# A change to a kernel

A Trainium2 kernel in raw Bass. Each change is traced through the code before it is run; then its result is given, and at the end why.

## The inputs

From the reference program:

~~~python
D_MODEL = 1024
BATCH = 1
SEQ = 256
DEPTH = 2
HEAD_DIM = 64
N_HEADS = D_MODEL // HEAD_DIM
A_HEADS = N_HEADS // 2
B_HEADS = N_HEADS - A_HEADS
B_KV_HEADS = max(1, B_HEADS // 4)
C_HEADS = N_HEADS
C_KV_HEADS = max(1, C_HEADS // 4)
MIX_WIDTH = N_HEADS * HEAD_DIM
A_PATTERNS = ((128, 1), (512, 4), (2048, 16))
A_BLOCK = 64
B_WINDOW = 128
B_BLOCK = 128
C_BLOCK = 128
GRID_W = 64
ROPE_THETA = 10000.0
ROPE_AXIS_DIM = HEAD_DIM // 2
ALIBI_MAX_BIAS = 8.0
RMS_EPS = 1e-6
MOE_GROUPS = 4
MOE_EXPERTS = 8
MOE_TOP_K = 2
MOE_D_FF = D_MODEL // 4
A_W = A_HEADS * HEAD_DIM
B_QW = B_HEADS * HEAD_DIM
B_KVW = B_KV_HEADS * HEAD_DIM
AB_SPLITS = (A_W, 2 * A_W, 3 * A_W, 3 * A_W + B_QW, 3 * A_W + B_QW + B_KVW)
AB_PROJ = 3 * A_W + B_QW + 2 * B_KVW
C_QW = C_HEADS * HEAD_DIM
C_KVW = C_KV_HEADS * HEAD_DIM
C_SPLITS = (C_QW, C_QW + C_KVW)
C_PROJ = C_QW + 2 * C_KVW
N_EVEN = (DEPTH + 1) // 2
N_ODD = DEPTH // 2
kernel_name = 'hybrid_dilated_window_axial_hmoe'
def setup_inputs(seed: int = 0) -> dict:
    key = jax.random.key(seed)
    ks = jax.random.split(key, 21)
    def nrm(k, shape, scale):
        return jax.random.normal(k, shape, jnp.float32) * scale
    def gain(k, shape):
        return 1.0 + 0.02 * jax.random.normal(k, shape, jnp.float32)
    return {
        'x': nrm(ks[0], (BATCH, SEQ, D_MODEL), 1.0),
        'mix_norm': gain(ks[1], (DEPTH, D_MODEL)),
        'ffn_norm': gain(ks[2], (DEPTH, D_MODEL)),
        'ab_w_in': nrm(ks[3], (N_EVEN, D_MODEL, AB_PROJ), D_MODEL ** -0.5),
        'a_q_norm': gain(ks[4], (N_EVEN, HEAD_DIM)),
        'a_k_norm': gain(ks[5], (N_EVEN, HEAD_DIM)),
        'b_q_norm': gain(ks[6], (N_EVEN, HEAD_DIM)),
        'b_k_norm': gain(ks[7], (N_EVEN, HEAD_DIM)),
        'b_sink': nrm(ks[8], (N_EVEN, B_HEADS), 0.5),
        'ab_w_out': nrm(ks[9], (N_EVEN, MIX_WIDTH, D_MODEL), MIX_WIDTH ** -0.5),
        'c_w_in': nrm(ks[10], (N_ODD, D_MODEL, C_PROJ), D_MODEL ** -0.5),
        'c_q_norm': gain(ks[11], (N_ODD, HEAD_DIM)),
        'c_k_norm': gain(ks[12], (N_ODD, HEAD_DIM)),
        'c_w_out': nrm(ks[13], (N_ODD, C_QW, D_MODEL), C_QW ** -0.5),
        'moe_group_w': nrm(ks[14], (DEPTH, D_MODEL, MOE_GROUPS), D_MODEL ** -0.5),
        'moe_group_b': nrm(ks[15], (DEPTH, MOE_GROUPS), 0.01),
        'moe_expert_w': nrm(ks[16], (DEPTH, MOE_GROUPS, D_MODEL, MOE_EXPERTS), D_MODEL ** -0.5),
        'moe_expert_b': nrm(ks[17], (DEPTH, MOE_GROUPS, MOE_EXPERTS), 0.01),
        'moe_w_gate': nrm(ks[18], (DEPTH, MOE_GROUPS, MOE_EXPERTS, D_MODEL, MOE_D_FF), D_MODEL ** -0.5),
        'moe_w_up': nrm(ks[19], (DEPTH, MOE_GROUPS, MOE_EXPERTS, D_MODEL, MOE_D_FF), D_MODEL ** -0.5),
        'moe_w_down': nrm(ks[20], (DEPTH, MOE_GROUPS, MOE_EXPERTS, MOE_D_FF, D_MODEL), MOE_D_FF ** -0.5),
    }
def setup_inputs(seed=0):
    import zlib
    import numpy as np
    out = dict(_drawn_inputs(seed))
    spreads = {}
    factors = {'a_q_norm': 4.461,
     'a_k_norm': 4.843,
     'b_q_norm': 4.103,
     'b_k_norm': 5.337,
     'c_q_norm': 6.049,
     'c_k_norm': 5.5,
     'moe_group_b': 4.681}
    for name, (base, spread) in spreads.items():
        noise = np.random.default_rng([zlib.crc32(name.encode()), seed]).standard_normal(out[name].shape)
        drawn = base * np.exp(spread * noise) if base else spread * noise
        out[name] = jnp.asarray(drawn.astype(out[name].dtype))
    for name, factor in factors.items():
        out[name] = (out[name] * factor).astype(out[name].dtype)
    return out
~~~

## The kernel

This version passes the check below. Parts that the changes do not touch are left out, as marked.

~~~python
from contextlib import ExitStack
import numpy as np
import concourse.bass as bass
from concourse import mybir
ALU = mybir.AluOpType
ACT = mybir.ActivationFunctionType
F32 = mybir.dt.float32
I32 = mybir.dt.int32
U32 = mybir.dt.uint32
AX = mybir.AxisListType.X
P = 128
D = 1024
SEQ = 256
NT = SEQ // P
NC = D // P
HD = 64
HEADS = 16
PAIRS = HEADS // 2
A_HEADS = B_HEADS = 8
GRID_W = 64
EPS = 1e-6
GROUPS, PER_GROUP = 4, 8
EXPERTS = GROUPS * PER_GROUP
DFF = 256
NR = GROUPS + EXPERTS
SLOTS = 32
ROUNDS = SEQ // SLOTS
BATCH = 4
BATCHES = EXPERTS // BATCH
HALF = 512
FAR = 1e30
UNIT = 2048
LOW, HIGH = 19, 4
STREAM = LOW + HIGH
SCRATCH = 1024
STAGE = BATCH
PER_BATCH = 3 * STAGE
PER_ROUND = 3 * EXPERTS
LOOP = 4
WIDE = 64
EXTRA_RING = 16
BEFORE_EXTRA = 4
SLABS = (9, 6)
OUTS = 4
S_GAIN = 0
S_IDENT = S_GAIN + 4 * NC
S_ONES = S_IDENT + P
S_HEADG = S_ONES + P
S_SINK = S_HEADG + 4
S_FIRST = S_SINK + B_HEADS
S_TRI = S_FIRST
S_IOTA = S_TRI + P
S_REV4 = S_IOTA + P
S_BASE = S_REV4 + GROUPS
S_GQ = S_BASE + EXPERTS
S_GK = S_GQ + HD
S_RW = S_GK + HD
S_RB = S_RW + 2 * NC * NR
S_FOUR = S_RB + 2 * NR
S_ALL = S_FOUR + SLOTS
def shape_constants():
    t = np.zeros((P, S_ALL), np.float32)
    t[:, S_IDENT:S_IDENT + P] = np.eye(P)
    t[:, S_TRI:S_TRI + P] = np.triu(np.ones((P, P)), 1)
    t[:, S_ONES:S_ONES + P] = 1.0
    t[:, S_FOUR:S_ALL] = np.tile(np.eye(SLOTS), (P // SLOTS, 1))
    t[:, S_IOTA:S_IOTA + P] = np.arange(1, P + 1)[None]
    t[:, S_REV4:S_REV4 + GROUPS] = np.float32(1.0e37) * np.arange(GROUPS, 0, -1)[None]
    t[:, S_BASE:S_BASE + EXPERTS] = SLOTS * np.arange(EXPERTS)[None] + 1
    return t
# ... lines 71 to 83 left out
def slope(i):
    return np.float32(2.0 ** (-8.0 * (i + 1) / HEADS))
def position_tables():
    q = (np.arange(NT)[None, :, None] * P + np.arange(P)[:, None, None])
    k = np.arange(SEQ)[None, None, :]
    dist = np.abs(q - k)
    count = (dist <= 64).astype(int)
    for window, dil in ((512, 4), (2048, 16)):
        count = count + ((dist % dil == 0) & (dist <= window // 2))
    walls = (np.where(count > 0, -np.log(np.maximum(count, 1)), FAR), np.where(dist <= 128, 0.0, FAR))
    t = [(slope(2 * (h % A_HEADS) + h // A_HEADS) * dist.astype(np.float32) + walls[h // A_HEADS].astype(np.float32))
         for h in range(HEADS)]
    return np.stack(t).astype(np.float32).reshape(HEADS, P, NT * SEQ)
SLAB_PLAN = [
    [("heads", 0, 0, 0), ("keys", 2, 0, 1), ("values", 4, 0, None),
     ("heads", 1, 2, 0), ("keys", 3, 2, 1), ("values", 5, 256, None),
     ("heads", 6, 4, 2), ("shared2", 8, 4, 3), ("heads", 7, 6, 2)],
    [("shared4", 4, 0, "k"), ("values", 5, 0, None),
     ("heads", 0, 0, "q"), ("heads", 1, 2, "q"), ("heads", 2, 4, "q"), ("heads", 3, 6, "q")],
]
def first_unit(layer, part):
    at = 0 if layer == 0 else SLABS[0] + OUTS + PER_ROUND
    return at + {"in": 0, "out": SLABS[layer], "experts": SLABS[layer] + OUTS}[part]
UNITS = first_unit(1, "experts") + PER_ROUND
PARTED = [first_unit(l, "experts") + j for l in range(2) for j in range(STAGE)]
FIRST_PART = UNIT // 4
def place_units():
    free = {s: (-1, None) for s in range(LOW)}
    loads = [-1] + [0] * STREAM
    where = []
    for layer in range(2):
        outs, experts = first_unit(layer, "out"), first_unit(layer, "experts")
        high = {s: (outs - 0.5, "heads") for s in range(LOW, LOW + HIGH)}
        high[STREAM] = (experts - 0.4, "stream")
        for n in range(first_unit(layer, "in"), experts + PER_ROUND):
            may = dict(free)
            if experts <= n < experts + PER_ROUND - LOW:
                may.update(high)
            s = min(may, key=lambda k: (may[k][0], k))
            loads[s] += 2 if may[s][1] in PARTED else 1
            where.append((s, loads[s], may[s][1]))
            seen = experts - 0.5 if outs <= n < experts else n
            (high if s >= LOW else free)[s] = (seen, n)
    return where
WHERE = place_units()
def hybrid_moe_kernel(nc, xT_d, small_d, bias_d, rope_d, ab_in, ab_out, c_in, c_out, gate_d, up_d, down_d, out_d):
    with ExitStack() as ctx:
        def sb(name, shape, dt=F32):
            return ctx.enter_context(nc.sbuf_tensor(name, shape, dt))
        def sem(name):
            return ctx.enter_context(nc.semaphore(name))
        low = [sb(f"ring{i}", [P, UNIT]) for i in range(LOW)]
        shared = sb("shared", [P, HIGH * UNIT])
        xT = sb("xT", [P, NC, SEQ])
        hT = sb("hT", [P, NC, SEQ])
        heads = sb("heads", [P, NC, SEQ])
        desk = sb("desk", [P, 2048])
        small = sb("small", [P, S_ALL])
# ... lines 142 to 165 left out
        banks = ctx.enter_context(nc.psum_tensor("banks", [P, 8, HALF], F32))
        def ring_of(n):
            s = WHERE[n][0]
            if s == STREAM:
                return xT[:, :, :].rearrange("p c t -> p (c t)")
            return low[s][:, :] if s < LOW else shared[:, (s - LOW) * UNIT:(s - LOW + 1) * UNIT]
# ... lines 172 to 183 left out
        VW = 640
# ... lines 185 to 210 left out
        last_scatter = [desk[:, at:at + SEQ] for at in (0, 256, 768, 1280)]
        r_e = desk[:, 1024:1536].rearrange("p (i t e) -> p i t e", i=8, t=NT)
        logit = desk[:, 1536:1536 + NT * NR].rearrange("p (t n) -> p t n", t=NT)
        tokens = hT[:, :, :].rearrange("p c t -> p (c t)").rearrange("p (t n) -> p t n", t=NT)
        gathered = heads[:, 0:4, :].rearrange("p c t -> p (c t)").rearrange("p (c s) -> p c s", c=NC)
        outputs = heads[:, 4:8, :].rearrange("p c t -> p (c t)")
        weighted4 = outputs.rearrange("p (t j n) -> p t j n", t=NT, j=BATCH)
        def bank(i):
            return banks[:, i, :]
        def bank2(i, a):
            return banks[:, i, :].rearrange("p (a b) -> p a b", a=a)
        UP_BANK = [0, 4]
        Y = [6, 7, 5, 1]
        s_gain = sem("gains_loaded")
        s_x = [sem(f"x_loaded{i}") for i in range(4)]
        s_w0 = [sem(f"first_slab_loaded{i}") for i in range(4)]
        s_small = sem("small_inputs_loaded")
        s_unit = [sem(f"unit_loaded{i}") for i in range(STREAM + 1)]
        s_rope = sem("rotations_loaded")
        s_used = sem("units_used")
        s_part = sem("first_parts_used")
        s_warm = sem("warm_up_ready")
        s_prep = sem("pool_prepared")
        s_pchain = sem("pool_chain")
        s_bias = [sem(f"bias_loaded{i}") for i in range(2)]
        s_dve = sem("dve_chain")
        s_h = sem("input_normalised")
        s_sqx = sem("squares_ready")
        s_presum = sem("squares_added")
        s_ms_ps = sem("square_sums_in_psum")
        s_rstd = sem("inverse_rms_ready")
        s_sqh = sem("head_squares")
        s_flat = sem("slab_normalised")
        s_slab = sem("slab_taken")
        s_val = sem("values_taken")
        s_hT_ps = sem("headT_in_psum")
        s_hT = sem("headT_ready")
# ... lines 248 to 284 left out
        class Signals:
            def __init__(self, name):
                self.unit = s_unit if name == "main" else [sem(f"extra_unit{i}") for i in range(EXTRA_RING)]
                self.used = s_used if name == "main" else sem("extra_units_used")
                self.slots = sem(name + "_slots_ready")
# ... lines 290 to 308 left out
        class Main:
            sig, slot = main, slot_main
            def __init__(self, layer):
                self.layer = layer
                self.unit0 = first_unit(layer, "experts")
                self.round = layer
            def index(self, step, place):
                return BATCHES * self.layer + place
            def weights(self, place, stage, j):
                return ring_of(self.unit0 + PER_BATCH * place + STAGE * stage + j)
            def arrived(self, eng, step, place, stage):
                for j in range(STAGE):
                    s, turn, _ = WHERE[self.unit0 + PER_BATCH * place + STAGE * stage + j]
                    eng.wait_ge(s_unit[s], 16 * turn)
            def used(self, step, place, stage):
                return self.unit0 + PER_BATCH * place + STAGE * (stage + 1)
        class Extra:
            sig, slot = extra, slot_extra
            def __init__(self, layer, rnd):
                self.layer = layer
                self.before = (ROUNDS - 1) * layer - 1 + rnd
                self.round = self.before
                self.turns = self.before * (PER_ROUND // EXTRA_RING) + 1
            def index(self, step, place):
                return self.before * BATCHES + 1 + (LOOP * step + place)
            def weights(self, place, stage, j):
                return low[(PER_BATCH * place + STAGE * stage + j) % EXTRA_RING][:, :]
            def arrived(self, eng, step, place, stage):
                for j in range(STAGE):
                    k = PER_BATCH * place + STAGE * stage + j
                    eng.wait_ge(extra.unit[k % EXTRA_RING],
                                16 * (k // EXTRA_RING + 1) + 16 * (LOOP * PER_BATCH // EXTRA_RING) * step + 16 * self.turns)
            def used(self, step, place, stage):
                return (PER_BATCH * place + STAGE * (stage + 1)) + LOOP * PER_BATCH * step + EXTRA_RING * self.turns
        PER_SLOTS = 5
        def after(eng, s, count):
            if not isinstance(count, int) or count > 0:
                eng.wait_ge(s, count)
        def start_signals(eng, per_batch):
            for s, count in per_batch:
                eng.sem_inc(s, count)
        def extra_rounds(eng, layer, one_round, counts):
            eng.wait_ge(s_most, layer + 1)
            most = eng.value_load(most_i[0:1, 0:1], min_val=0, max_val=SEQ)
            with eng.If(most > SLOTS):
# ... lines 354 to 359 left out
                eng.wait_ge(extra.combined, (ROUNDS - 1) * BATCHES * (layer + 1) + 1)
                eng.wait_ge(extra.used, (ROUNDS - 1) * PER_ROUND * (layer + 1) + EXTRA_RING)
                eng.wait_ge(extra.chain, 8 * ((ROUNDS - 1) * BATCHES * (layer + 1) + 1))
            with eng.Else():
                for s, count in counts:
                    eng.sem_inc(s, (ROUNDS - 1) * count)
        def per_round(per_batch):
            return [(s, BATCHES * count) for s, count in per_batch]
        def all_batches(eng, layer, batch, one_round, counts):
            rd = Main(layer)
            for b in range(BATCHES):
                if b == BEFORE_EXTRA:
                    extra_rounds(eng, layer, one_round, counts)
                batch(rd, 0, b)
        def loop_batches(eng, rd, batch):
            with eng.Fori(0, BATCHES // LOOP) as step:
                for place in range(LOOP):
                    batch(rd, step, place)
        def pair_place(layer, i):
            if layer == 1:
                return i // 2, (HD * (i // 2),) * 2
            if i < A_HEADS // 2:
                return i, (2 * HD * i, 2 * HD * i + HD)
            g = (2 * i - A_HEADS) // 4
            return 4 + g, (512 + HD * g,) * 2
        QK_SLAB = [[1, 4, 7, 8], [2, 3, 4, 5]]
        V_SLAB = [[2, 5, 7, 7], [1, 1, 1, 1]]
        SLAB_BANK = [[6, 7, 2, 6, 7, 6, 7, 6, 7], [2, 3, 6, 7, 6, 7]]
        NORM = [[(0, 1), (3, 4), (6, 7), (8,)], [(0,), (2,), (3,), (4,), (5,)]]
        def parts(slab, *which):
            return [("slab", slab, part) for part in which]
        def rows(*pieces):
            return [("project", cp, k) for cp, k in pieces]
        def each(what, *indices):
            return [(what, i, 0) for i in indices]
# ... lines 395 to 433 left out
        LAST_ROWS = (
            each("residual", 3) + rows((3, 0), (3, 1), (3, 2)) + each("turn_prob", 7) + rows((3, 3), (3, 4), (3, 5))
            + each("prob_values", 7) + rows((3, 6)))
        ORDER = [ORDER_0 + LAST_ROWS, ORDER_1 + LAST_ROWS]
        TURNS = [[], []]
# ... lines 439 to 444 left out
        def turns_before(layer, slab):
            return (len(TURNS[0]) if layer else 0) + sum(t[0] < slab for t in TURNS[layer])
        def norm_slabs_before(layer, slab):
            n = sum(k != "values" for k, *_ in SLAB_PLAN[0]) if layer else 0
            return n + sum(k != "values" for k, *_ in SLAB_PLAN[layer][:slab])
        NORMED = [(lay, s) for lay in range(2) for s in range(SLABS[lay]) if SLAB_PLAN[lay][s][0] != "values"]
        def values_before(layer, slab):
            n = sum(k in ("values", "shared2") for k, *_ in SLAB_PLAN[0]) if layer else 0
            return n + sum(k in ("values", "shared2") for k, *_ in SLAB_PLAN[layer][:slab])
        def slab_taken(eng, layer, s):
            if SLAB_PLAN[layer][s][0] == "values":
                eng.wait_ge(s_val, values_before(layer, s) + 1)
            else:
                eng.wait_ge(s_sqh, norm_slabs_before(layer, s) + 1)
        def head_rows(layer, s, k, part):
            which = part if SLAB_PLAN[layer][s][0] == "shared4" else k
            return normed[:, which, :].rearrange("p (t n) -> p t n", t=NT)
        def unnormed(layer, s):
            if layer == 0 and SLAB_PLAN[0][s][0] == "shared2":
                return halves
            buffers = normed if layer == 0 else unturned
            return buffers[:, norm_slabs_before(layer, s) % 2, :].rearrange("p (t n) -> p t n", t=NT)
        TOKEN_BANK = [[2, 3], [0, 4]]
        block = ctx.enter_context(nc.Block())
        @block.sync
        def _(sp):
            w0 = ab_in[0].rearrange("p (c n) -> p c n", c=NC)
            r0 = ring_of(0).rearrange("p (c n) -> p c n", c=NC)
            sp.dma_start(small[:, S_GAIN:S_FIRST], small_d[:, S_GAIN:S_FIRST]).then_inc(s_gain, 16)
            for i in range(4):
                sp.dma_start(r0[:, 2 * i:2 * i + 2, :], w0[:, 2 * i:2 * i + 2, :]).then_inc(s_w0[i], 16)
            def load(n, src):
                s, turn, was = WHERE[n]
                if was == "heads":
                    sp.wait_ge(s_att, PAIRS * (1 if n < first_unit(1, "in") else 2))
                elif was == "stream":
                    sp.wait_ge(s_logit_ps, 1 if n < first_unit(1, "in") else 2)
                elif was is not None:
                    sp.wait_ge(s_used, was + 1)
                sp.dma_start(ring_of(n), src).then_inc(s_unit[s], 16)
            def load_part(n, src, part):
                s, _, was = WHERE[n]
                cols = slice(0, FIRST_PART) if part == 0 else slice(FIRST_PART, UNIT)
                if part == 0:
                    sp.wait_ge(s_part, 1 if n < first_unit(1, "in") else 2)
                else:
                    sp.wait_ge(s_used, was + 1)
                sp.dma_start(ring_of(n)[:, cols], src[:, cols]).then_inc(s_unit[s], 16)
            for layer in range(2):
                if layer:
                    sp.wait_ge(s_used, 1 + max(n for n in range(first_unit(1, "in")) if LOW <= WHERE[n][0] < STREAM))
                    sp.dma_start(rope_all, rope_d[:, :]).then_inc(s_rope, 16)
                for s in range(layer == 0, SLABS[layer]):
                    load(first_unit(layer, "in") + s, (ab_in, c_in)[layer][s])
                    if layer == 0 and s == 2:
                        sp.dma_start(small[:, S_FIRST:S_ALL], small_d[:, S_FIRST:S_ALL]).then_inc(s_small, 16)
                        for u in extra.unit:
                            sp.sem_inc(u, 16)
                for s in range(OUTS):
                    load(first_unit(layer, "out") + s, (ab_out, c_out)[layer][s])
                weights = (gate_d, up_d, down_d)
                def expert_unit(k):
                    return weights[k % PER_BATCH // STAGE][layer, BATCH * (k // PER_BATCH) + k % STAGE]
                def load_round(rd):
                    sp.wait_ge(extra.used, EXTRA_RING * rd.turns)
                    for k in range(PER_ROUND):
                        if k >= EXTRA_RING:
                            sp.wait_ge(extra.used, EXTRA_RING * rd.turns + k - EXTRA_RING + 1)
                        e = BATCH * (k // PER_BATCH) + k % STAGE
                        sp.dma_start(low[k % EXTRA_RING][:, :], weights[k % PER_BATCH // STAGE][layer, e])\
                            .then_inc(extra.unit[k % EXTRA_RING], 16)
                for k in range(PER_ROUND):
                    if k == PER_BATCH * BEFORE_EXTRA:
                        extra_rounds(sp, layer, load_round, [(u, 16 * PER_ROUND // EXTRA_RING) for u in extra.unit])
                    n = first_unit(layer, "experts") + k
                    if WHERE[n][2] in PARTED:
                        if WHERE[n][2] == first_unit(layer, "experts"):
                            for part in range(2):
                                for j in range(STAGE):
# ... lines 524 to 526 left out
            for i in range(4):
                sp.wait_ge((s_fin_a, s_fin_v)[i % 2], i // 2 + 1)
                sp.dma_start(out_d[:, 2 * i:2 * i + 2, :], xT[:, 2 * i:2 * i + 2, :]).then_inc(s_done, 16)
            sp.wait_ge(s_done, 64)
        @block.gpsimd
        def _(pool):
            n = [0]
            def link(ins):
                n[0] += 1
                ins.then_inc(s_pchain, 1)
                pool.wait_ge(s_pchain, n[0])
            pool.wait_ge(s_gain, 16)
            G = nc.gpsimd
# ... lines 540 to 560 left out
        PREP_SINK, PREP_ROUTER, PREP_ROPE = 1, 3, 3 + 2 * NT * 3
        @block.tensor
        def _(pe):
            def slab_weights(layer, s):
                return ring_of(first_unit(layer, "in") + s).rearrange("p (c n) -> p c n", c=NC)
            def slab_arrived(layer, s):
                where, turn, _ = WHERE[first_unit(layer, "in") + s]
                pe.wait_ge(s_unit[where], 16 * turn)
            def open_slab(layer):
                if layer:
# ... lines 571 to 581 left out
            def sums(layer):
                pe.wait_ge(s_presum, layer + 1)
                if layer == 0:
                    pe.wait_ge(s_gain, 16)
                for t in range(NT):
                    ins = pe.matmul(bank(4)[:, t:t + 1], first_sq[:, t * P:(t + 1) * P], ones[:, 0:1],
                                    start=True, stop=True)
                ins.then_inc(s_ms_ps, 1)
            def slab(layer, s, part):
# ... lines 591 to 602 left out
                if part == 3:
                    ins.then_inc(s_used, 1)
            def turn(layer, s, half):
                done = turns_before(layer, s)
                k = norm_slabs_before(layer, s) % 2
# ... lines 608 to 655 left out
            def prob_values(layer, i):
                pe.wait_ge(s_pT, HEADS * layer + 2 * i + 2)
                pe.wait_ge(s_val, values_before(layer, V_SLAB[layer][i // 2] + 1))
                after(pe, s_att, PAIRS * layer + i)
                _, cols = pair_place(layer, i)
                for c in range(NT):
                    for r in range(2):
                        ins = pe.matmul(bank(4)[r * HD:(r + 1) * HD, 0:SEQ], values[:, c, cols[r]:cols[r] + HD],
                                        probT[:, r, c, :], start=(c == 0), stop=(c == NT - 1))
                ins.then_inc(s_pv_ps, 1)
            def residual(layer, cp):
                if cp != 2:
                    return
                pe.wait_ge(s_hT, turns_before(layer, SLABS[layer]))
                if layer == 0:
                    pe.wait_ge(s_x[cp], 16)
                pe.matmul(bank(Y[cp]), ident, xT[:, 2 * cp:2 * cp + 2, :].rearrange("p c t -> p (c t)"),
                          start=True, stop=False, skip_group_check=True)
            def project(layer, cp, k):
                n = first_unit(layer, "out") + k // 2
                if k == 0 and cp != 2:
                    pe.wait_ge(s_res, 3 * layer + (1, 2, 0, 3)[cp])
                pe.wait_ge(s_att, PAIRS * layer + k + 1)
                pe.wait_ge(s_unit[WHERE[n][0]], 16 * WHERE[n][1])
                w = ring_of(n).rearrange("p (c n) -> p c n", c=2)
                for c in (2 * cp, 2 * cp + 1):
                    ins = pe.matmul(bank2(Y[cp], 2)[:, c % 2, :], w[:, k % 2, c * P:(c + 1) * P], attT[:, k, :],
                                    start=False, stop=(k == PAIRS - 1 and c % 2 == 1), skip_group_check=True)
                if k == PAIRS - 1:
                    ins.then_inc(*((s_used, OUTS) if cp == 3 else (s_proj, 1)))
            def warm_up(b, src, count):
                for _ in range(count):
                    pe.matmul(bank(b)[:, 0:P], src, src, start=True, stop=True)
            def turn_tokens(layer, cp):
                pe.wait_ge((s_xv, s_xa)[cp % 2], 2 * layer + cp // 2 + 1)
                for t in range(NT):
                    for c in (2 * cp, 2 * cp + 1):
                        ins = pe.transpose(bank(TOKEN_BANK[c // 4][t])[:, c % 4 * P:(c % 4 + 1) * P],
                                           xT[:, c, t * P:(t + 1) * P], ident)
                    if cp % 2:
                        ins.then_inc(s_tt_ps, 1)
            def router(layer):
# ... lines 698 to 706 left out
                for c in range(NC):
                    wide = small[:, S_RW + (layer * NC + c) * NR:S_RW + (layer * NC + c) * NR + WIDE]
                    for t in range(NT):
                        ins = pe.matmul(bank(2)[:, t * WIDE:(t + 1) * WIDE], xT[:, c, t * P:(t + 1) * P], wide,
                                        start=(c == 0 and t == 0), stop=(c == NC - 1), skip_group_check=True)
                ins.then_inc(s_logit_ps, 1)
                pe.wait_ge(s_raw, NT * (layer + 1))
# ... lines 714 to 725 left out
                    ins = pe.matmul(bank(4)[:, 0:EXPERTS], ones, picked[:, t, :], start=(t == 0), stop=(t == NT - 1))
                ins.then_inc(s_count_ps, 1)
                warm_up(0, ident, 5)
            def turn_scatter(layer, g):
                pe.wait_ge(main.weighted, g + 1)
                for j in range(BATCH):
                    for t in range(NT):
                        ins = pe.transpose(bank2(2 + j // 2, 4)[:, 2 * (j % 2) + t, :], weighted4[:, t, j, :], ident)
                    if j % 2:
                        ins.then_inc(s_sct_ps, 1)
            def last_outputs(rd, g):
                pe.wait_ge(main.silu, g + 1)
                for k in range(2):
                    ins = pe.transpose(bank(4)[:, (2 + k) * P:(3 + k) * P], silu[:, k * P:(k + 1) * P], ident)
                ins.then_inc(main.turned, 1)
                warm_up(0, ident, 8)
                pe.wait_ge(s_sct_a, rd.layer + 1)
                pe.wait_ge(s_sct_v, rd.layer + 1)
                def arrived(stage, j):
                    n = rd.unit0 + PER_BATCH * (BATCHES - 1) + stage * STAGE + j
                    pe.wait_ge(s_unit[WHERE[n][0]], 16 * WHERE[n][1])
                    return ring_of(n)
                def up(j):
                    w = arrived(1, j).rearrange("p (c n) -> p c n", c=NC)
                    if j == 1:
                        pe.wait_ge(main.hiddenT, g + 1)
                    elif j >= 2:
                        pe.wait_ge(s_hidT, BATCH * rd.layer + j - 1)
                    for i in range(2):
                        for q in range(4):
                            ins = pe.matmul(bank(UP_BANK[j % 2])[q * SLOTS:(q + 1) * SLOTS, 0:DFF],
                                            gathered[:, 2 * q + i, j * SLOTS:(j + 1) * SLOTS], w[:, 2 * q + i, :],
                                            start=(i == 0), stop=(i == 1))
                    ins.then_inc(main.used, 1)
                def add_up(j):
                    pe.wait_ge(s_up, BATCH * rd.layer + j + 1)
                    for k in range(2):
                        ins = pe.matmul(bank(UP_BANK[j % 2])[:, DFF + k * SLOTS:DFF + (k + 1) * SLOTS],
                                        last_up[j % 2][:, k * P:(k + 1) * P], four, start=True, stop=True)
                    ins.then_inc(s_upT_ps, 1)
                def down(j):
                    w = arrived(2, j).rearrange("p (c n) -> p c n", c=2)
                    pe.wait_ge(s_hidT, BATCH * rd.layer + j + 1)
                    if j >= 2:
                        pe.wait_ge((s_out_a, s_out_v)[j % 2], 2 * rd.layer + 1)
                    for k in range(2):
                        for q in range(4):
                            ins = pe.matmul(bank2(2 + j % 2, 2)[q * SLOTS:(q + 1) * SLOTS, j // 2, :],
                                            hiddenT[:, k, j * SLOTS:(j + 1) * SLOTS], w[:, k, q * DFF:(q + 1) * DFF],
                                            start=(k == 0), stop=(k == 1))
                    ins.then_inc(s_down_ps, 1)
                def combine(j):
                    pe.wait_ge((s_out_a, s_out_v)[j % 2], 2 * rd.layer + j // 2 + 1)
                    for i in range(2):
                        for q in range(4):
                            rows = slice(q * SLOTS, (q + 1) * SLOTS)
                            ins = pe.matmul(bank2(Y[q], 2)[:, i, :],
                                            outputs[rows, j * DFF + i * P:j * DFF + (i + 1) * P], last_scatter[j][rows, :],
                                            start=False, stop=(j == BATCH - 1 and i == 1), skip_group_check=True)
                            if i == 0 and q == 0:
                                ins.then_inc(s_used, 1)
                            if j == BATCH - 1 and i == 1:
                                ins.then_inc(s_y, 1)
                for j in range(BATCH):
                    up(j)
                    warm_up(3, ident, 5 if j < BATCH - 1 else 3)
                    add_up(j)
                down(0)
                down(1)
                for j in range(BATCH):
                    combine(j)
                    if j + 2 < BATCH:
                        down(j + 2)
                pe.sem_inc(main.out_ps, 2)
            def batch(rd, step, place):
                sig, g = rd.sig, rd.index(step, place)
                last = sig is main and place == BATCHES - 1
                if sig is main and place == 0:
                    pe.wait_ge(s_tok, 4 * (rd.layer + 1))
                after(pe, sig.out_a, g)
                after(pe, sig.out_v, g)
                for t in range(NT):
                    pe.wait_ge(sig.onehot, NT * g + t + 1)
                    for c in range(NC):
                        ins = pe.matmul(bank(2 + c // 4)[:, c % 4 * P:(c % 4 + 1) * P], tokens[:, t, c * P:(c + 1) * P],
                                        onehot[:, 0, t, :], start=(t == 0 and c % 4 == 0), stop=(t == NT - 1),
                                        skip_group_check=True)
                        if t == NT - 1 and c % 4 == 3:
                            ins.then_inc(sig.gather_ps, 1)
                pe.wait_ge(s_most, rd.layer + 1)
                after(pe, sig.scatter, g)
                after(pe, sig.hidden, g)
                for stage in range(1 if last else 2):
                    rd.arrived(pe, step, place, stage)
                    for c in range(NC):
                        if stage == 0 and c % 4 == 0:
                            pe.wait_ge(sig.gather, 2 * g + c // 4 + 1)
                        for j in range(BATCH):
                            w = rd.weights(place, stage, j).rearrange("p (c n) -> p c n", c=NC)
                            ins = pe.matmul(bank((4, 0)[stage])[j * SLOTS:(j + 1) * SLOTS, 0:DFF],
                                            gathered[:, c, j * SLOTS:(j + 1) * SLOTS], w[:, c, :],
                                            start=(c == 0), stop=(c == NC - 1))
                        if sig is main and place == 0 and stage == 0 and (c + 1) * DFF == FIRST_PART:
                            ins.then_inc(s_part, 1)
                    ins.then_inc(sig.used, STAGE)
# ... lines 831 to 841 left out
                pe.wait_ge(sig.hiddenT, g + 1)
                rd.arrived(pe, step, place, 2)
                for half in range(2):
                    for k in range(2):
                        for j in range(BATCH):
                            w = rd.weights(place, 2, j).rearrange("p (c n) -> p c n", c=2)
                            ins = pe.matmul(bank(2 + half)[j * SLOTS:(j + 1) * SLOTS, :],
                                            hiddenT[:, k, j * SLOTS:(j + 1) * SLOTS],
                                            w[:, k, half * HALF:(half + 1) * HALF],
                                            start=(k == 0), stop=(k == 1))
                    ins.then_inc(sig.out_ps, 1)
# ... lines 853 to 862 left out
            def one_round(rd):
                loop_batches(pe, rd, batch)
# ... lines 865 to 891 left out
        def _(act):
            A = nc.scalar
            def begin(layer):
                for cp in range(4):
                    if layer == 0:
                        act.wait_ge(s_x[cp], 16)
                        src = xT[:, 2 * cp:2 * cp + 2, :].rearrange("p c t -> p (c t)")
                    else:
                        act.wait_ge(s_h, 4 * layer + cp + 1)
                        src = bank(Y[cp])
                        A.activation(xT[:, 2 * cp:2 * cp + 2, :].rearrange("p c t -> p (c t)"), src, ACT.Copy)
                    A.activation(first_sq[:, cp * HALF:(cp + 1) * HALF], src, ACT.Square).then_inc(s_sqx, 1)
            def values_of(layer, s):
                kind, _, col, _ = SLAB_PLAN[layer][s]
                ps = bank2(SLAB_BANK[layer][s], NT)
                first, cols = (col, ps) if kind == "values" else (512, ps[:, :, 2 * HD:4 * HD])
                act.wait_ge(s_used, first_unit(layer, "in") + s + 1)
                act.wait_ge(s_rstd, 2 * layer + 1)
                for t in range(NT):
                    ins = A.activation(values[:, t, first:first + cols.shape[-1]], cols[:, t, :],
                                       ACT.Copy, scale=rstd[:, t:t + 1])
                ins.then_inc(s_val, 1)
            def slab(layer, s):
                kind, _, _, _ = SLAB_PLAN[layer][s]
                if kind == "values":
                    if layer == 0:
                        values_of(layer, s)
                    return
                act.wait_ge(s_used, first_unit(layer, "in") + s + 1)
                ps = bank2(SLAB_BANK[layer][s], NT)
                if kind == "shared2":
# ... lines 923 to 930 left out
                A.activation(square[:, i % 2, 0:NT * w].rearrange("p (t n) -> p t n", t=NT), ps[:, :, 0:w],
                             ACT.Square).then_inc(s_sqh, 1)
            def take_heads(layer, s, half):
                i = turns_before(layer, s)
                for (ts, kind, tile, g, part) in TURNS[layer]:
# ... lines 936 to 960 left out
            def load_bias(h):
                act.dma_start(bias[:, h % 2, :, :].rearrange("p t k -> p (t k)"), bias_d[h]).then_inc(s_bias[h % 2], 16)
            def take_probT(layer, i):
                for r in range(2):
                    act.wait_ge(s_pT_ps, HEADS * layer + 2 * i + r + 1)
                    after(act, s_pv_ps, PAIRS * layer + i)
                    A.activation(probT[:, r, :, :], bank2(2 + r, NT), ACT.Copy).then_inc(s_pT, 1)
            def take_att(layer, i):
                act.wait_ge(s_pv_ps, PAIRS * layer + i + 1)
                A.activation(attT[:, i, :], bank(4)[:, 0:SEQ], ACT.Copy).then_inc(s_att, 1)
            def residual(layer, cp):
                if cp < 2:
                    slab_taken(act, layer, max(s for s in range(SLABS[layer]) if SLAB_BANK[layer][s] == Y[cp]))
                elif layer == 0:
                    act.wait_ge(s_sc, NT * HEADS)
                else:
                    act.wait_ge(s_p, HEADS * (layer + 1))
                A.activation(bank(Y[cp]), xT[:, 2 * cp:2 * cp + 2, :].rearrange("p c t -> p (c t)"), ACT.Copy)\
                    .then_inc(s_res, 1)
            def router(layer):
                def copy(cp):
                    A.activation(xT[:, 2 * cp:2 * cp + 2, :].rearrange("p c t -> p (c t)"), bank(Y[cp]), ACT.Copy)\
                        .then_inc(s_xa, 1)
                def squares(half, t):
                    n = 2 * half + t
                    act.wait_ge(s_tt_ps, 4 * layer + n + 1)
                    A.activation(sq[:, n * HALF:(n + 1) * HALF], bank(TOKEN_BANK[half][t]), ACT.Square,
                                 accum_out=token_ss[:, t, half:half + 1]).then_inc(s_ss, 1)
                act.wait_ge(s_proj, 3 * layer + 2)
                copy(1)
                act.wait_ge(s_used, first_unit(layer, "experts"))
                copy(3)
                for half, t in ((0, 1), (1, 0), (1, 1)):
# ... lines 994 to 1006 left out
            def last_outputs(rd, g):
# ... lines 1008 to 1012 left out
                for j in range(BATCH):
                    act.wait_ge(main.used, rd.used(0, BATCHES - 1, 0) + j + 1)
                    if j >= 2:
                        act.wait_ge(s_upT_ps, BATCH * layer + j - 1)
                    A.activation(last_up[j % 2], bank(UP_BANK[j % 2])[:, 0:DFF], ACT.Copy).then_inc(s_up, 1)
                for j in (0, 2):
                    act.wait_ge(s_down_ps, BATCH * layer + j + 1)
                    A.activation(outputs[:, j * DFF:(j + 1) * DFF], bank2(2, 2)[:, j // 2, :], ACT.Copy)\
                        .then_inc(s_out_a, 1)
                act.sem_inc(main.scatter, 1)
                act.sem_inc(main.out_a, 1)
            def batch(rd, step, place):
                sig, g = rd.sig, rd.index(step, place)
                act.wait_ge(sig.used, rd.used(step, place, 0))
                after(act, sig.hidden, g)
                A.activation(silu, bank(4)[:, 0:DFF], ACT.Silu).then_inc(sig.silu, 1)
                if sig is main and place == BATCHES - 1:
                    last_outputs(rd, g)
                    return
                act.wait_ge(sig.turned, g + 1)
                A.activation(hiddenT, bank2(4, 4)[:, 0:2, :], ACT.Copy).then_inc(sig.hiddenT, 1)
                A.activation(scatter, bank(4)[:, 2 * P:4 * P], ACT.Copy).then_inc(sig.scatter, 1)
                act.wait_ge(sig.out_ps, 2 * g + 1)
                A.activation(outputs[:, 0:HALF], bank(2), ACT.Copy).then_inc(sig.out_a, 1)
            def one_round(rd):
                loop_batches(act, rd, batch)
            def finish():
                for cp in (0, 2):
                    act.wait_ge(s_y, 4 + cp + 1)
                    A.activation(xT[:, 2 * cp:2 * cp + 2, :].rearrange("p c t -> p (c t)"), bank(Y[cp]), ACT.Copy)\
                        .then_inc(s_fin_a, 1)
# ... lines 1044 to 1074 left out
        def _(dve):
            n = [0]
            V = nc.vector
            def link(ins):
                n[0] += 1
                ins.then_inc(s_dve, 1)
                dve.wait_ge(s_dve, n[0])
            def inverse_root(y, v, k):
                half, cube = newton[:, 0, 0:k], newton[:, 1, 0:k]
                link(V.tensor_scalar(half.bitcast(I32), v.bitcast(I32), 1, None, ALU.logical_shift_right))
                link(V.tensor_scalar(y.bitcast(I32), half.bitcast(I32), -1.0, float(0x5f3759df), ALU.mult, ALU.add))
                for _ in range(3):
                    link(V.tensor_tensor(half, y, y, ALU.mult))
                    link(V.scalar_tensor_tensor(cube, half, -0.5, v, ALU.mult, ALU.mult))
                    link(V.scalar_tensor_tensor(y, cube, 1.5, y, ALU.add, ALU.mult))
            def mean_squares(layer):
                dve.wait_ge(s_ms_ps, layer + 1)
                link(V.tensor_scalar(mean[:, :], bank(4)[:, 0:NT], 1.0 / D, EPS, ALU.mult, ALU.add))
                link(V.tensor_scalar(head_eps[:, :], mean[:, :], HD * EPS, None, ALU.mult))
            def token_squares(layer):
                dve.wait_ge(s_tt_ps, 4 * layer + 1)
                V.tensor_copy(tokens[:, 0, 0:HALF], bank(TOKEN_BANK[0][0])).then_inc(s_raw, 1)
                dve.wait_ge(s_raw, NT * layer + 1)
                link(V.tensor_tensor_reduce(sq[:, 0:HALF], tokens[:, 0, 0:HALF], tokens[:, 0, 0:HALF], 1.0, 0.0,
                                            ALU.mult, ALU.add, token_ss[:, 0, 0:1]))
                dve.wait_ge(s_ss, 3 * layer + 1)
                V.tensor_copy(tokens[:, 1, 0:HALF], bank(TOKEN_BANK[0][1])).then_inc(s_raw, 1)
                dve.wait_ge(s_ss, 3 * (layer + 1))
                link(V.tensor_tensor(mean[:, :], token_ss[:, :, 0], token_ss[:, :, 1], ALU.add))
                link(V.tensor_scalar(mean[:, :], mean[:, :], 1.0 / D, EPS, ALU.mult, ALU.add))
            def inverse_rms():
                inverse_root(rstd[:, :], mean[:, :], NT)
                dve.sem_inc(s_rstd, 1)
# ... lines 1108 to 1173 left out
                    def quarter(v, b):
                        return v.rearrange("p (h a b j) -> p h a b j", a=2, b=2, j=16)[:, :, :, b, :]
# ... lines 1176 to 1218 left out
            def normalise_prob(layer, h):
                g, b = HEADS * layer + h, h % 2
                dve.wait_ge(s_p, g + 1)
                if layer == 0 and h >= A_HEADS:
                    link(V.tensor_tensor(rowsum[:, b, :], rowsum[:, b, :], sink_e[:, b, :], ALU.add))
                link(V.reciprocal(rowinv[:, b, :], rowsum[:, b, :]))
                for t in range(NT):
                    ins = V.tensor_scalar(prob[:, b, t, :], prob[:, b, t, :], rowinv[:, b, t:t + 1], None, ALU.mult)
                ins.then_inc(s_norm, 1)
            def flat(v):
                return v.rearrange("p i t -> p (i t)")
            def take_residual(layer):
                for cp in (0, 2):
                    dve.wait_ge(s_proj, 3 * layer + cp + 1)
                    V.tensor_copy(xT[:, 2 * cp:2 * cp + 2, :].rearrange("p c t -> p (c t)"), bank(Y[cp]))\
                        .then_inc(s_xv, 1)
            def router(layer):
                G = [r_g[:, i, :, :] for i in range(6)]
                E = [r_e[:, i, :, :] for i in range(8)]
                S = [r_s[:, i, :] for i in range(12)]
                rev4 = small[:, S_REV4:S_REV4 + GROUPS].unsqueeze(1).to_broadcast([P, NT, GROUPS])
                def over(s, k):
                    return s.unsqueeze(2).to_broadcast([P, NT, k])
# ... lines 1242 to 1277 left out
            def router_weights(layer):
                G5 = r_g[:, 5, :, :]
                S = [r_s[:, i, :] for i in range(12)]
                dve.wait_ge(s_re, 2 * layer + 2)
                link(V.tensor_reduce(S[7], G5, AX, ALU.add))
                link(V.tensor_scalar(S[8], S[6], 1.0, None, ALU.add))
                link(V.tensor_tensor(S[9], S[8], S[7], ALU.mult))
                link(V.reciprocal(weight[:, 0, :], S[9]))
                link(V.tensor_tensor(weight[:, 1, :], weight[:, 0, :], S[6], ALU.mult))
            def largest_count(layer):
                dve.wait_ge(s_count_ps, layer + 1)
                link(V.tensor_reduce(most_f[:, :], bank(4)[0:1, 0:EXPERTS], AX, ALU.max))
                V.tensor_copy(most_i[:, :], most_f[:, :]).then_inc(s_most, 1)
            def begin_round(rd):
                sig, links = rd.sig, [0]
                def then(ins):
                    links[0] += 1
                    ins.then_inc(sig.slots, 1)
                    dve.wait_ge(sig.slots, PER_SLOTS * rd.round + links[0])
# ... lines 1297 to 1309 left out
            def batch(rd, step, place):
# ... lines 1311 to 1350 left out
                if last:
# ... lines 1352 to 1354 left out
                    for j in range(BATCH):
                        dve.wait_ge(s_upT_ps, BATCH * rd.layer + j + 1)
                        at = slice(j * SLOTS, (j + 1) * SLOTS)
                        V.tensor_tensor(hiddenT[:, :, at],
# ... lines 1359 to 1361 left out
                    for j in (1, 3):
                        dve.wait_ge(s_down_ps, BATCH * rd.layer + j + 1)
                        V.tensor_copy(outputs[:, j * DFF:(j + 1) * DFF], bank2(3, 2)[:, j // 2, :]).then_inc(s_out_v, 1)
                    dve.sem_inc(sig.out_v, 1)
# ... lines 1366 to 1371 left out
            def one_round(rd):
                begin_round(rd)
                loop_batches(dve, rd, batch)
            def finish():
                for cp in (1, 3):
                    dve.wait_ge(s_y, 4 + cp + 1)
                    V.tensor_copy(xT[:, 2 * cp:2 * cp + 2, :].rearrange("p c t -> p (c t)"), bank(Y[cp]))\
                        .then_inc(s_fin_v, 1)
# ... lines 1380 to 1405 left out
def chunks_first(w):
    n, _, f = w.shape
    return np.ascontiguousarray(w.reshape(n, NC, P, f).transpose(0, 2, 1, 3)).reshape(n, P, NC * f)
def slabs_of(w, layer):
    cols = [col for _, col, _, _ in SLAB_PLAN[layer]]
    return chunks_first(np.stack([w[:, 256 * c:256 * c + 256] for c in cols]))
def rows_first(w, n):
    return np.ascontiguousarray(w.reshape(n, 2, P, D).transpose(0, 2, 1, 3)).reshape(n, P, 2 * D)
# ... lines 1414 to 1433 left out
def kernel(**inputs):
# ... lines 1435 to 1453 left out
    args = [nc.dram_tensor(name, a.shape, F32, kind="ExternalInput").ap() for name, a in arrays.items()]
    out = nc.dram_tensor("out_xT", (P, NC, SEQ), F32, kind="ExternalOutput").ap()
# ... lines 1456 to 1460 left out
~~~

## The check

Each version is built for the chip and then run in the instruction-level simulator with its race detector on. The run must end, and the outputs must be finite and agree with the reference within bounds. A version can fail by a data race, a semaphore race, a deadlock, NaN or inf, wrong values, a read of memory that it has not written, or a refusal by the build. The simulator fills memory that was never written with NaN and refuses most reads of bytes that still belong to an earlier tile.

## Change 1, to the kernel above

~~~diff
--- before.py
+++ after.py
@@ -107,6 +107,7 @@
 UNITS = first_unit(1, "experts") + PER_ROUND
 PARTED = [first_unit(l, "experts") + j for l in range(2) for j in range(STAGE)]
 FIRST_PART = UNIT // 4
+HALVED = [first_unit(l, "experts") + PER_ROUND - 1 for l in range(2)]
 def place_units():
     free = {s: (-1, None) for s in range(LOW)}
     loads = [-1] + [0] * STREAM
@@ -120,7 +121,7 @@
             if experts <= n < experts + PER_ROUND - LOW:
                 may.update(high)
             s = min(may, key=lambda k: (may[k][0], k))
-            loads[s] += 2 if may[s][1] in PARTED else 1
+            loads[s] += 2 if may[s][1] in PARTED or n in HALVED else 1
             where.append((s, loads[s], may[s][1]))
             seen = experts - 0.5 if outs <= n < experts else n
             (high if s >= LOW else free)[s] = (seen, n)
@@ -481,6 +482,11 @@
                     sp.wait_ge(s_logit_ps, 1 if n < first_unit(1, "in") else 2)
                 elif was is not None:
                     sp.wait_ge(s_used, was + 1)
+                if n in HALVED:
+                    for k in range(2):
+                        half = slice(k * D, (k + 1) * D)
+                        sp.dma_start(ring_of(n)[:, half], src[:, half]).then_inc(s_unit[s], 16)
+                    return
                 sp.dma_start(ring_of(n), src).then_inc(s_unit[s], 16)
             def load_part(n, src, part):
                 s, _, was = WHERE[n]
@@ -741,9 +747,9 @@
                 warm_up(0, ident, 8)
                 pe.wait_ge(s_sct_a, rd.layer + 1)
                 pe.wait_ge(s_sct_v, rd.layer + 1)
-                def arrived(stage, j):
+                def arrived(stage, j, half=1):
                     n = rd.unit0 + PER_BATCH * (BATCHES - 1) + stage * STAGE + j
-                    pe.wait_ge(s_unit[WHERE[n][0]], 16 * WHERE[n][1])
+                    pe.wait_ge(s_unit[WHERE[n][0]], 16 * (WHERE[n][1] - (n in HALVED) * (1 - half)))
                     return ring_of(n)
                 def up(j):
                     w = arrived(1, j).rearrange("p (c n) -> p c n", c=NC)
@@ -764,11 +770,11 @@
                                         last_up[j % 2][:, k * P:(k + 1) * P], four, start=True, stop=True)
                     ins.then_inc(s_upT_ps, 1)
                 def down(j):
-                    w = arrived(2, j).rearrange("p (c n) -> p c n", c=2)
                     pe.wait_ge(s_hidT, BATCH * rd.layer + j + 1)
                     if j >= 2:
                         pe.wait_ge((s_out_a, s_out_v)[j % 2], 2 * rd.layer + 1)
                     for k in range(2):
+                        w = arrived(2, j, k).rearrange("p (c n) -> p c n", c=2)
                         for q in range(4):
                             ins = pe.matmul(bank2(2 + j % 2, 2)[q * SLOTS:(q + 1) * SLOTS, j // 2, :],
                                             hiddenT[:, k, j * SLOTS:(j + 1) * SLOTS], w[:, k, q * DFF:(q + 1) * DFF],
@@ -792,10 +798,12 @@
                     add_up(j)
                 down(0)
                 down(1)
-                for j in range(BATCH):
-                    combine(j)
-                    if j + 2 < BATCH:
-                        down(j + 2)
+                combine(0)
+                down(2)
+                combine(1)
+                combine(2)
+                down(3)
+                combine(3)
                 pe.sem_inc(main.out_ps, 2)
             def batch(rd, step, place):
                 sig, g = rd.sig, rd.index(step, place)
~~~

### Trace

1. The hunks, in order.
 - `HALVED` names the last expert unit of each layer.
 - `place_units` counts two loads for such a unit, which alters `WHERE[n][1]` and all later turns of its slot.
 - `load` issues two DMAs for it, columns 0:1024 and 1024:2048, each adding 16 to `s_unit[s]`.
 - `arrived` in the PE's `last_outputs` gains `half`, and waits for 16 less when `half` is 0.
 - `down` fetches `w` inside the `k` loop.
 - The tail becomes combine 0, down 2, combine 1, combine 2, down 3, combine 3. It touches banks 2 and 3, the Y banks 6, 7, 5 and 1, and `s_down_ps`, `s_out_a`, `s_out_v`, `s_used`, `s_y`.

2. Unit numbers. Layer 0 has 9 slabs and 4 outs, so experts begin at 13, and `HALVED[0]` = 13 + 96 - 1 = 108. Layer 1 starts at 109, its experts at 109 + 6 + 4 = 119, so `HALVED[1]` = 214. In `last_outputs`, n = unit0 + 12·7 + 4·2 + 3 = unit0 + 95, which matches at j = 3 only. For j = 0, 1 and 2 `(n in HALVED)` is 0, so both halves wait on the ordinary full turn.

3. Could a halved unit replace a `PARTED` one and need more than two loads? `PARTED` is 13..16 and 119..122. High slots are allowed only while n < 90 in layer 0, so units 90..108 go to the 19 low slots, oldest first. Each low slot is taken once there, and unit 108 gets the most recently seen one. Units 13..16 had been replaced long before. Layer 1 repeats this with 119 as base. The `or` therefore adds exactly 2 for two DMAs.

4. Does the deferred total stay right? Let T be `WHERE[108][1]`. Before the load the semaphore holds 16(T-2); after both DMAs it holds 16T. A layer 1 load of that slot counts from T, and its consumer waits for 16(T+1). The count closes. Lines 524-526, which select the loader, are partly left out; the printed test sends only units whose `was` is in `PARTED` along the split route.

5. Are the halves cut where the consumer reads? `rows_first` lays a down weight out as two blocks of D = 1024 columns. `rearrange("p (c n) -> p c n", c=2)` makes `w[:, 0]` columns 0:1024 and `w[:, 1]` columns 1024:2048. `half = slice(k * D, (k + 1) * D)` covers these exactly, 4 KiB per partition, inside UNIT = 2048. Both operands are plain SBUF and DRAM ranges of equal shape.

6. Is the overwrite of the slot guarded? `sp.wait_ge(s_used, was + 1)` stands before both DMAs, as the branch follows the `elif`. Both halves wait for the old reader.

7. Does the new order starve anything? Before the tail, downs 0 and 1 bring `s_down_ps` to 4·layer + 2. `combine(0)` waits for `s_out_a` ≥ 2·layer + 1, met by ACT after down 0. `down(2)` waits for that same value and raises `s_down_ps` to +3. `combine(1)` waits for `s_out_v` +1, met by DVE after down 1. `combine(2)` waits for `s_out_a` +2; ACT's j = 2 copy needs `s_down_ps` at +3, already raised by `down(2)`. `down(3)` needs `s_out_v` +1, and `combine(3)` needs +2, which DVE gives after down 3. No wait looks ahead of its producer.

8. Bank reuse and the s_used promise. `down(2)` writes the second half of bank 2 after ACT's j = 0 copy; `down(3)` writes that of bank 3 after DVE's j = 1 copy. While ACT reads bank 2 for j = 2, PE writes bank 3 or the Y banks only after `combine(2)`'s wait. `combine(j)` accumulates into 6, 7, 5 and 1, and neither 2 nor 3 is among them. Only `combine(3)` sets `stop` and `s_y`, and it is still last.
 `s_used` is 13 + 92 = 105 after the ups. `combine(2)` raises it to 108 after `down(2)`, releasing unit 107, and `combine(3)` to 109 after `down(3)`, releasing 108. MATMULs complete in program order by the Trainium skill's TensorE page, so the release is true.

9. Does moving `arrived` lose a wait? For j = 0..2 it is run twice with the same value, the first time before the first read of `w`. For j = 3 it waits for 16(T-1) before k = 0 and 16T before k = 1. The added waits only shift position relative to `s_hidT`.

10. What can meet the 16(T-1) wait? Before it the semaphore stands at 16(T-2), since the previous load had to be consumed before its `was + 1`. The two new DMAs are issued back to back by SP, with no wait between them, and both increment `s_unit[s]`. So the wait needs 16 of the 32 possible increments, and nothing says they are those of the first DMA. For instance, nine engines may post for the first half and seven for the second, giving 16 while seven engines' share of columns 0:1024 is missing.

11. Does queue order close it? The Trainium skill's DMA page says that a DMA's engines finish independently, that completion is not FIFO per issuing engine, and that two DMAs in flight on one semaphore can satisfy an intermediate threshold before the first has landed. It asks for one semaphore per in-flight transfer. Each engine's increment covers only its own earlier writes, so nothing orders all 16 shares. The suspicion stands.

12. Does another wait before `down(3)` cover both halves? The preceding waits from `down(0)` on are on `s_hidT`, `s_out_v`, `s_out_a` and the `s_unit` of units 105..107, which lie in other slots as the 19 last units take distinct slots. `s_hidT` comes from the up path. None depends on unit 108. Lines are left out of DVE's last branch, but a wait there on this unit cannot be assumed.

13. Contrast with the split loads already present. `load_part` also gives two increments to one semaphore, but its printed consumer, `Main.arrived`, waits for `16 * turn`, the sum of both, which only full completion meets. The first slab uses four separate semaphores `s_w0[i]` for its pieces. The intermediate threshold on two unordered DMAs is new with `half=0`.

14. Weighing. Layout, turns, slot release, bank use and the reordered tail close. The remaining fault is the wait for 16(T-1) on `s_unit`, present for units 108 and 214: increments of either half can meet it. The race is structural and does not need unlucky data; layer 0 meets it first. It also leaves the k = 0 read of `down(3)` unordered with the first DMA's write, but the ambiguous wait is the prior fault. The forecast is a semaphore race. A pass would require the checker to treat same-queue DMA completions as ordered.

Verdict before the run: it fails with a semaphore race (chance of passing: 13 in 100).

### Result

The version failed with a semaphore race.

~~~text
SemaphoreRace: PE (I-3757) waits for semaphore $127 unit_loaded17 >= 80, which can be met by SP (I-668) (incremented it to 80) and also by SP (I-669) (incremented it to 96): on hardware the wait may pass after either.
~~~

## Trying a fix

Step 10 found it: PE's wait for `unit_loaded17` >= 80 is its 16(T-1) with T = 6, and SP's I-668 and I-669 are the two half loads. The first half needs its own semaphore; the other printed split loads already avoid such a threshold.

~~~diff
--- before.py
+++ after.py
@@ -122,5 +122,5 @@
                 may.update(high)
             s = min(may, key=lambda k: (may[k][0], k))
-            loads[s] += 2 if may[s][1] in PARTED or n in HALVED else 1
+            loads[s] += 2 if may[s][1] in PARTED else 1
             where.append((s, loads[s], may[s][1]))
             seen = experts - 0.5 if outs <= n < experts else n
@@ -231,4 +231,5 @@
         s_used = sem("units_used")
         s_part = sem("first_parts_used")
+        s_half = sem("first_halves_loaded")
         s_warm = sem("warm_up_ready")
         s_prep = sem("pool_prepared")
@@ -486,5 +487,5 @@
                     for k in range(2):
                         half = slice(k * D, (k + 1) * D)
-                        sp.dma_start(ring_of(n)[:, half], src[:, half]).then_inc(s_unit[s], 16)
+                        sp.dma_start(ring_of(n)[:, half], src[:, half]).then_inc((s_half, s_unit[s])[k], 16)
                     return
                 sp.dma_start(ring_of(n), src).then_inc(s_unit[s], 16)
@@ -750,5 +751,8 @@
                 def arrived(stage, j, half=1):
                     n = rd.unit0 + PER_BATCH * (BATCHES - 1) + stage * STAGE + j
-                    pe.wait_ge(s_unit[WHERE[n][0]], 16 * (WHERE[n][1] - (n in HALVED) * (1 - half)))
+                    if n in HALVED and half == 0:
+                        pe.wait_ge(s_half, 16 * (rd.layer + 1))
+                    else:
+                        pe.wait_ge(s_unit[WHERE[n][0]], 16 * WHERE[n][1])
                     return ring_of(n)
                 def up(j):
~~~

Each half now has its own full count: `s_half` reaches 16 and 32 over the layers, and `s_unit` gains 16 per halved unit, so the turn counts one load again. Layer 1's increment of `s_half` follows layer 0's wait through `s_used`. PE waits for both halves before releasing the slot. The risks are one more semaphore against the 256 on the core, of which some are reserved, with a total that rests partly on left-out lines, and a hidden fault in the reordered tail. Both look small. Chance of passing: 90 in 100.

The patched version passed the check.

The run confirms that the semaphore race is gone and no other fault shows; the patched version was not run on a chip. The patch cures the fault: each wait now needs every increment of the DMA it stands for. Nothing of the change is given up, since `down(3)` can still start on the first half. The new tail order passed together with the split and was not run alone. No other printed place needs mending.

## Why change 1 failed

The deciding rule is in the message and in the Trainium skill's DMA page: a partial count on a semaphore that two DMAs in flight share does not show which bytes have landed. Before the change each such unit came by one DMA, and its consumer waited for `16 * WHERE[n][1]`, the full count. A chip could be harmed: the k = 0 matmuls of `down(3)` could read columns 0:1024 before all had landed (not run).

The trace in hindsight. The forecast was right, by the right cause. Steps 10 and 11 decided it, and step 13 correctly set the full-sum wait apart from the intermediate one. Step 14's "layer 0 meets it first" fits the message: the placement rule gives unit 108 slot 17 and turn 6. Step 8 has one false clause: "PE writes bank 3 or the Y banks only after `combine(2)`'s wait". `combine(1)` writes the Y banks before that wait. Its conclusion holds, since those banks are not 2 or 3. Steps 4 and 12 touched left-out lines and said so. The patched version keeps the new tail order, which settles that order for the simulator.

To carry over. When one load is split into two DMAs so that a consumer can start on the first piece, check that no increment of the second piece can count towards the early wait. Either the two pieces raise different semaphores, or the second piece's increment is ordered after that wait or after the full count of the first piece. A partial threshold on a semaphore shared by both in-flight DMAs does not show which one landed.
